# A change to a kernel

A Trainium2 kernel in raw Bass. Each change is traced through the code before it is run; then its result is given, and at the end why.

## The inputs

From the reference program:

~~~python
D_MODEL = 1024
BATCH = 1
SEQ = 256
DEPTH = 1
N_HEADS = 8
N_KV_HEADS = 2
HEAD_DIM = 64
WINDOW = 128
BLOCK = 128
ATTN_Q = N_HEADS * HEAD_DIM
ATTN_KV = N_KV_HEADS * HEAD_DIM
N_BUCKETS = 32
MAX_EXACT = N_BUCKETS // 2
MAX_DISTANCE = 128
GM_WIDTH = 512
GM_GROUPS = 4
GM_GROUP_DIM = GM_WIDTH // GM_GROUPS
GM_CHUNK = 128
IN_WIDTH = ATTN_Q + 2 * ATTN_KV + 2 * GM_WIDTH + 2 * D_MODEL
N_GROUPS = 4
EXPERTS_PER_GROUP = 8
N_EXPERTS = N_GROUPS * EXPERTS_PER_GROUP
TOP_K = 2
D_EXPERT = 512
MOE_BLOCK = 128
EPS = 1e-6
NEG = -1e30
DEPTH_2 = 2
CHUNK = 64
CONV_CH = 512
CONV_WIDTH = 3
GLA_HEADS = 4
GLA_DK = 64
GLA_DV = 128
GLA_KW = GLA_HEADS * GLA_DK
GLA_VW = GLA_HEADS * GLA_DV
GATE_RANK = 16
GATE_NORMALIZER = 16.0
GATE_LOG_MIN = -1.0
MIX_WIDTH = CONV_CH + GLA_VW
IN_WIDTH_2 = 3 * CONV_CH + 2 * GLA_KW + 2 * GLA_VW + GATE_RANK
D_FF = 2816
N_EXPERTS_2 = 8
D_FF_EXPERT = 2816
N_DENSE = (DEPTH_2 + 1) // 2
N_MOE = DEPTH_2 // 2
LN_EPS = 1e-5
RMS_EPS = 1e-6
def setup_inputs(seed=0):
    out = dict(first_inputs(seed))
    for name, value in second_inputs(seed + 1).items():
        if name != "x":
            out[name + "_2"] = value
    return out
def setup_inputs(seed=0):
    import zlib
    import numpy as np
    out = dict(_drawn_inputs(seed))
    spreads = {}
    factors = {'sinks': 4.456,
     'gm_ln_g': 3.038,
     'gm_ln_b': 2.764,
     'b_router_g': 8.0,
     'b_router_e': 3.885,
     'gk_b_2': 7.548,
     'gla_norm_w_2': 5.591}
    for name, (base, spread) in spreads.items():
        noise = np.random.default_rng([zlib.crc32(name.encode()), seed]).standard_normal(out[name].shape)
        drawn = base * np.exp(spread * noise) if base else spread * noise
        out[name] = jnp.asarray(drawn.astype(out[name].dtype))
    for name, factor in factors.items():
        out[name] = (out[name] * factor).astype(out[name].dtype)
    return out
~~~

## The kernel

This version passes the check below. Parts that the changes do not touch are left out, as marked.

~~~python
from contextlib import ExitStack
import math
import numpy as np
import concourse.bass as bass
from concourse import mybir
F32 = mybir.dt.float32
I32 = mybir.dt.int32
ALU = mybir.AluOpType
ACT = mybir.ActivationFunctionType
AX = mybir.AxisListType.X
P = 128
D = 1024
KD = D // P
T = 256
TT = T // P
# ... lines 16 to 19 left out
HEADS, HD, GROUP_HEADS = 8, 64, 4
POOL_HEADS = (6, 7)
ATTN_SCALE = HD ** -0.5
BUCKETS, MAX_EXACT, MAX_DISTANCE = 32, 16, 128
NEG = -1e30
RMS_EPS = 1e-6
# ... lines 26 to 34 left out
AW = 6 * D * 2 // (NE1 // 2)
CAP1, CAP2 = 64, 128
EPG1, EPG2 = SL // CAP1, SL // CAP2
GH, DK, DV, CK = 4, 64, 128, 64
GK_DIV, GK_MIN = 16.0, -1.0
ALPHA = 4.0 ** 0.25
SH1, SC1, G1, SH2, SC2, G2 = range(6)
SQ, SK, SV, SGU, SGV, SGA, SGB = 0, 512, 640, 768, 1280, 1792, 2816
def bucket_starts():
    n = np.arange(1, 4 * MAX_DISTANCE)
    large = MAX_EXACT + (np.log(n.astype(np.float32) / np.float32(MAX_EXACT))
                         / np.float32(math.log(MAX_DISTANCE / MAX_EXACT))
                         * np.float32(BUCKETS - MAX_EXACT)).astype(np.int32)
    bucket = np.where(n < MAX_EXACT, n, np.minimum(large, BUCKETS - 1))
    return [float(n[np.argmax(bucket >= b)]) for b in range(1, BUCKETS)]
class Count:
    def __init__(self, sem):
        self.sem, self.n = sem, 0
# ... lines 53 to 55 left out
    def take(self, dmas):
        i, s = self.seq, self.seq % SLOTS
        self.seq += 1
        self.loads[s] += 16 * dmas
        return s, self.loads[s], (i - SLOTS + 1 if i >= SLOTS else None)
    def loop(self, n, body):
        base, loads = self.seq, list(self.loads)
# ... lines 63 to 69 left out
def build(nc, a, out):
    with ExitStack() as ctx:
        def sb(name, shape, dt=F32):
            return ctx.enter_context(nc.sbuf_tensor(name, shape, dt))
        def sem(name):
            return ctx.enter_context(nc.semaphore(name))
# ... lines 76 to 78 left out
        tok = sb("tok", [P, TT, D])
        colsB = sb("colsB", [P, KD, P])
        gB = sb("gB", [P, 2, D])
        rowB = sb("rowB", [P, 2, D])
        arena = sb("arena", [P, 13824])
        ident = sb("ident", [P, P])
        triu = sb("triu", [P, P])
        chunk_triu = sb("chunk_triu", [P, P])
        chunk_tril = sb("chunk_tril", [P, P])
        colA = sb("colA", [P, 104])
# ... lines 89 to 91 left out
        scale_col = sb("scale_col", [P, KD])
        w_router = sb("w_router", [P, KD, 36])
        b_router = sb("b_router", [P, 36])
# ... lines 95 to 104 stand in the diff
        slot_of = sb("slot_of", [P, TT, NE1 + EPG1])
        chosen_by = sb("chosen_by", [P, TT, NE1])
        fits = sb("fits", [P, 2], I32)
        iota = sb("iota", [P, SL])
        ones = sb("ones", [P, P])
# ... lines 110 to 112 left out
        glnB = sb("glnB", [P, DV])
        def view(start, *shape):
            n = int(np.prod(shape))
            v = arena[:, start:start + n]
            if len(shape) == 2:
                v = v.rearrange("p (a b) -> p a b", a=shape[0])
            if len(shape) == 3:
                v = v.rearrange("p (a b c) -> p a b c", a=shape[0], b=shape[1])
            return v
        bias = view(0, HEADS, 384)
# ... lines 123 to 129 left out
        guT = view(8704, 4, T)
        gaT = view(9728, KD, T)
# ... lines 132 to 137 stand in the diff
        posrow = view(11904, T).bitcast(I32)
        relB = view(12160, BUCKETS * HEADS)
# ... lines 140 to 143 left out
        cbT = view(0, 4, T)
        ccT = view(1024, 4, T)
        ygT = view(1024, 4, T)
        zT = view(2048, 4, T + 2)
# ... lines 148 to 151 left out
        sg_tok = view(5640, TT, 512)
# ... lines 153 to 160 left out
        o_tok = view(11528, TT, 512)
        conv = view(11528, 4, T)
# ... lines 163 to 167 left out
        y_slot = view(5120, D)
        pick = view(6144, TT, SL)
        pickw = view(6400, TT, SL)
        pickT = view(6656, TT, P)
        ada_w = view(6912, KD, AW)
        ada_part = view(13056, AW)
        ps = ctx.enter_context(nc.psum_tensor("ps", [P, 8, CH], F32))
        ring_full = [sem(f"ring_full{i}") for i in range(SLOTS)]
        ring_free = sem("ring_free")
        v_full, v_free, a_full, a_free = sem("v_full"), sem("v_free"), sem("a_full"), sem("a_free")
# ... lines 178 to 189 stand in the diff
                 "probs_ready", "pT_ready", "ya_ready", "yb_ready", "merged_ready", "rows_used", "hT2_used",
                 "router_logits", "glow_ready", "gk_abs", "gk_exp1", "gk_ready", "gla_in", "gla_scores",
                 "states_ready", "o_normed", "mix_ready", "sink_ready", "dve_step", "layer_used", "x_ready", "ada_mac", "chosen_ready", "fits_ready")
        S = {s: Count(sem(s)) for s in names}
        H = {s: c.sem for s, c in S.items()}
# ... lines 195 to 198 left out
        def chunk_k(w, c0, c1):
            return w.rearrange("(k p) n -> p k n", p=P)[:, :, c0:c1]
        def slot(s, kt, cols):
            return ring[:, s, 0:kt * cols].rearrange("p (k n) -> p k n", k=kt)
# ... lines 203 to 208 left out
        MOE1_SEQ = 12 + 7 + 5
# ... lines 210 to 215 stand in the diff
            r = Ring()
            def load(parts):
                s, _, free = r.take(len(parts))
                if free is not None:
                    sp.wait_ge(ring_free, free)
                at = 0
                for src in parts:
                    kt, n = src.shape[1], src.shape[2]
                    sp.dma_start(ring[:, s, at:at + kt * n].rearrange("p (k n) -> p k n", k=kt), src)\
                      .then_inc(ring_full[s], 16)
                    at += kt * n
# ... lines 227 to 261 left out
            s, _, free = r.take(10)
            sp.wait_ge(ring_free, free)
            for half in range(2):
                q_src = w[:, half * 256:half * 256 + 256].rearrange("(k p) (j d) -> p j k d", p=P, d=HD)
                for j in range(4):
                    sp.dma_start(slot(s, KD, 768)[:, :, j * P + half * HD:j * P + half * HD + HD], q_src[:, j])\
                      .then_inc(ring_full[s], 16)
            sp.dma_start(slot(s, KD, 768)[:, :, 512:640], chunk_k(w, SK, SV)).then_inc(ring_full[s], 16)
# ... lines 270 to 278 stand in the diff
            for layer in range(2):
                w = a["w_in_2"][layer]
                for c0, c1 in C_IN2:
# ... lines 282 to 290 left out
            sp.wait_ge(stored, 16)
# ... lines 292 to 330 stand in the diff
            for b in range(BUCKETS):
                for i, h in enumerate(POOL_HEADS):
# ... lines 333 to 337 left out
                for i, h in enumerate(POOL_HEADS):
                    ins = pool.tensor_tensor(bias[:, h, :], bias[:, h, :], pool_add[i], ALU.add)
# ... lines 340 to 362 stand in the diff
            for layer in range(2):
# ... lines 364 to 370 stand in the diff
            def load(dst, src, s):
                act.dma_start(dst, src, allow_slow_non_contiguous=True).then_inc(s, 16)
# ... lines 373 to 399 left out
            def group():
                act.wait_ge(a_full, na[0] + 1)
                na[0] += 1
                return 4 + (na[0] - 1) % 4
# ... lines 404 to 456 left out
            for layer in range(2):
# ... lines 458 to 467 left out
                act.activation(enbT, ps[:, bank, :].rearrange("p (a b) -> p a b", a=2), ACT.Exp, scale=-1.0)\
# ... lines 469 to 474 stand in the diff
                    act.wait_ge(H["mix_ready"], 2)
# ... lines 476 to 487 left out
        def _(dve):
            nv, nf = [0], [0]
            def step(ins, name="dve_step", wait=True):
                c = S[name]
                c.n += 1
                ins.then_inc(c.sem, 1)
                if wait:
                    dve.wait_ge(c.sem, c.n)
                return ins
            def group():
                nf[0] += 1
                dve.wait_ge(v_full, nf[0])
                nv[0] += 1
                return (nv[0] - 1) % 4
            def freed(ins):
                ins.then_inc(v_free, 1)
            def freed_wait(ins):
                ins.then_inc(v_free, 1)
                dve.wait_ge(v_free, nv[0])
            def bank2(b):
# ... lines 508 to 515 stand in the diff
            step(dve.tensor_scalar(hi_r, posrow, 16, None, ALU.arith_shift_right))
# ... lines 517 to 528 left out
            step(dve.tensor_copy(relD[:, 0:HEADS], relB[:, 0:HEADS]), wait=False)
# ... lines 530 to 536 stand in the diff
            freed_wait(dve.tensor_copy(colB[:, :], ps[:, b, 0:96]))
            step(dve.tensor_copy(stat[:, 120:121], colA[:, 0:1]), "cols_ready")
            for t in range(2):
                b = group()
                freed_wait(dve.tensor_tensor(wsT[:, 2 * t:2 * t + 2, :], ps[:, b, 0:256].rearrange("p (a b) -> p a b", a=2),
# ... lines 542 to 547 left out
            with dve.Fori(0, 3) as h:
                for c in range(4):
                    dve.wait_ge(ring_full[c], h * 16 + 16)
                    w = slot(c, KD, CH)
                    for k in range(KD):
                        if k == 0:
                            ins = dve.tensor_scalar(ada_sum[c % 2], w[:, 0, :], csT[:, 0, 0:1], None, ALU.mult)
                        else:
                            ins = dve.scalar_tensor_tensor(out=ada_sum[c % 2], in0=w[:, k, :],
# ... lines 557 to 565 left out
            def gates(m, one):
                for g, s in enumerate((G1, G2)):
                    step(dve.tensor_copy(colsB[:, :, :], sec(s, m).unsqueeze(2).to_broadcast([P, KD, P])),
                         "gate_cols", wait=False)
                    for half in range(2):
                        b = group()
# ... lines 572 to 602 stand in the diff
            def rms(dst):
# ... lines 604 to 610 left out
            def transposed(scale, shift):
# ... lines 612 to 620 left out
                step(dve.memset(stat[:, 122:123], 0.0), "hT_ready", wait=False)
# ... lines 622 to 624 left out
            step(rms(tok), "tokens_normed", wait=False)
            step(dve.scalar_tensor_tensor(out=scale_col[:, :], in0=sec(SC1), scalar=1.0, in1=colA[:, 56:64],
# ... lines 627 to 632 stand in the diff
            b = group()
            freed(dve.tensor_copy(kT, ps[:, b, 0:T]))
# ... lines 635 to 637 left out
            step(dve.memset(stat[:, 123:124], 0.0), "qkv_ready", wait=False)
            def layer_norm(w, v, g, b, eps):
# ... lines 640 to 651 left out
                for t in range(TT):
                    step(dve.tensor_scalar(v[:, t, :], v[:, t, :], stat[:, 108 + 2 * t:109 + 2 * t],
# ... lines 654 to 668 stand in the diff
                step(dve.tensor_tensor(tok[:, t, 0:512].rearrange("p (a b) -> p a b", a=4), bank4(b), bsB[:, :, :], ALU.add))
                freed(dve.tensor_tensor(guT[:, :, t * P:(t + 1) * P], guT[:, :, t * P:(t + 1) * P],
# ... lines 671 to 677 stand in the diff
                h0 = 4 * g if g < 2 else 2 * (g - 2)
# ... lines 679 to 682 left out
                freed_wait(dve.scalar_tensor_tensor(out=pg, in0=ps[:, b, :].rearrange("p (a b) -> p a b", a=nh),
# ... lines 684 to 688 left out
            for blk in range(2):
# ... lines 690 to 695 stand in the diff
            for g in range(6):
# ... lines 697 to 701 left out
            for g in range(6):
                b = group()
                freed_wait(dve.tensor_copy(pT[:, g, :], ps[:, b, :]))
                step(dve.memset(stat[:, 126:127], 0.0), "pT_ready", wait=False)
            for blk in range(2):
                b = group()
# ... lines 708 to 726 stand in the diff
                                                      in1=tok[:, t, c0:c1], op0=ALU.mult, op1=ALU.add))
            gated_sum(0, 1.0, [(0, 512), (512, 1024)])
            step(rms(tok), "tokens_normed", wait=False)
# ... lines 730 to 787 left out
            def slots(layer, ne, cap, extra):
                for t in range(TT):
                    for half in range(2):
                        b = group()
# ... lines 792 to 797 stand in the diff
                place = slot_of[:, :, 0:ne]
                step(dve.tensor_scalar(place, ps[:, b, 0:2 * ne].rearrange("p (a b) -> p a b", a=2), 1.0, None, ALU.add))
                step(dve.tensor_tensor(place, place, chosen_by[:, :, 0:ne], ALU.mult))
# ... lines 801 to 809 stand in the diff
            dve.wait_ge(ada_step, 1)
            def ada_sums(i):
                dve.wait_ge(ada_full, i * 16 + 16)
                for k in range(KD):
                    if k == 0:
                        ins = dve.tensor_scalar(ada_part, ada_w[:, 0, :], csT[:, 1, 0:1], None, ALU.mult)
                    else:
                        ins = dve.scalar_tensor_tensor(out=ada_part, in0=ada_w[:, k, :], scalar=csT[:, 1, k:k + 1],
# ... lines 818 to 824 left out
            def unit(q, u, j, e, last, weight, seq, first):
# ... lines 826 to 831 left out
                if last:
                    dve.wait_ge(ring_free, seq + 1)
                    for t in range(TT):
                        for half in range(2):
# ... lines 836 to 838 left out
                            else:
                                ins = dve.scalar_tensor_tensor(out=dst, in0=ps[:, 2 * t + half, :], scalar=weight(t),
# ... lines 841 to 940 left out
            for layer in range(2):
# ... lines 942 to 954 left out
                for dst in (q2T, k2T, k_tok):
                    b = group()
                    freed_wait(dve.tensor_copy(dst, bank2(b)))
                for t in range(TT):
                    b = group()
                    freed_wait(dve.tensor_copy(v2[:, t, :], ps[:, b, :]))
# ... lines 961 to 976 stand in the diff
                step(dve.tensor_scalar(gkt, gk, -1.0, None, ALU.mult))
                step(dve.tensor_tensor(gku, gk, gkt, ALU.min), "gk_abs")
                dve.wait_ge(gk_e, layer + 1)
                step(dve.tensor_scalar(gku, gku, 1.0, None, ALU.add), "gk_exp1")
# ... lines 981 to 987 stand in the diff
                step(dve.tensor_tensor(k_tok, k_tok, er, ALU.mult), "gla_in")
                for par in range(2):
                    b = group()
# ... lines 991 to 996 stand in the diff
                        freed_wait(dve.tensor_copy(state[:, 0, :, :], ps[:, b, 0:2 * DV].rearrange("p (a b) -> p a b", a=2)))
                    else:
                        for f in range(2):
                            ins = dve.scalar_tensor_tensor(out=state[:, c, f, :], in0=state[:, c - 1, f, :],
                                                           scalar=ebT[:, f, c * CK + CK - 1:c * CK + CK],
# ... lines 1002 to 1028 stand in the diff
                    dve.wait_ge(got_rows, rows_got)
                    layer_norm(D, x, rowB[:, 0, :], rowB[:, 1, :], LN_EPS)
# ... lines 1031 to 1063 left out
        def _(pe):
# ... lines 1065 to 1067 left out
            def mm(*args, **kw):
                ins = pe.matmul(*args, **kw)
                if owed[0]:
                    ins.then_inc(ring_free, 1)
                    owed[0] = False
                    return None
                return ins
# ... lines 1075 to 1081 left out
            def free():
                assert not owed[0]
                owed[0] = True
            def gv_():
                if nv[0] >= 4:
                    pe.wait_ge(v_free, nv[0] - 3)
                nv[0] += 1
                return (nv[0] - 1) % 4
            def ga_():
                if na[0] >= 4:
                    pe.wait_ge(a_free, na[0] - 3)
                na[0] += 1
                return 4 + (na[0] - 1) % 4
            def take(dmas=1):
                s, full, _ = r.take(dmas)
                pe.wait_ge(ring_full[s], full)
                return s
            def transposes(src, n, rows_, bank, rid=P):
# ... lines 1100 to 1106 stand in the diff
            pe.wait_ge(got_spatial, 32)
            for t in range(2):
                transposes(lambda j: prob[:, 0, (2 * t + j) * P:(2 * t + j + 1) * P], 2, P, gv_()).then_inc(v_full, 1)
# ... lines 1110 to 1137 left out
            def feature_major(w, rhs, tiles, bank, cols=lambda f: f * P, kt=KD, m=P):
                for i, f in enumerate(tiles):
                    for k in range(kt):
                        last = mm(ps[0:m, bank, i * T:(i + 1) * T], w[:, k, cols(f):cols(f) + m], rhs(k),
                                         start=(k == 0), stop=(k == kt - 1))
                return last
# ... lines 1144 to 1148 left out
            def h_rhs(k):
                return hT[:, k, :]
# ... lines 1151 to 1156 stand in the diff
            gates(0)
            s = take(10)
            w = slot(s, KD, 768)
            for g in range(2):
                feature_major(w, h_rhs, (2 * g, 2 * g + 1), gv_()).then_inc(v_full, 1)
# ... lines 1162 to 1187 left out
            for g in range(6):
# ... lines 1189 to 1191 left out
                for i in range(nh):
                    hd = h0 + i
                    base, j = HD * (hd // GROUP_HEADS), hd % GROUP_HEADS
                    q0, keys = (0, P) if g < 2 else (P, T)
# ... lines 1196 to 1201 stand in the diff
            for blk in range(2):
                pe.wait_ge(H["pT_ready"], 2 + 4 * blk)
                bank = gv_()
                for hd in range(HEADS):
                    base, kv = HD * (hd % 2), hd // GROUP_HEADS
# ... lines 1207 to 1215 left out
                last.then_inc(v_full, 1)
            pe.wait_ge(H["ya_ready"], 1)
            for c in range(2):
                s = take()
                for g in range(2):
# ... lines 1221 to 1231 stand in the diff
                for t in range(TT):
                    token_major(lambda k, t: gaT[:, k, t * P:(t + 1) * P], slot(s, KD, CH), t, 0, CH, gv_())\
                        .then_inc(v_full, 1)
# ... lines 1235 to 1385 left out
            for layer in range(2):
# ... lines 1387 to 1451 left out
                for par in range(2):
                    base, bank = DK * par, gv_()
                    for t in range(TT):
                        for f in range(2):
                            at = (2 * t + f) * P
                            hd = 2 * f + par
                            last = mm(ps[:, bank, at:at + DV], scT[:, par, 2 * t + f, :],
                                      v2[:, t, hd * DV:(hd + 1) * DV], start=True, stop=False,
                                      skip_group_check=True)
                            for c in (2 * t, 2 * t + 1):
# ... lines 1462 to 1464 left out
                                last = mm(ps[ob:ob + CK, bank, at:at + DV],
                                          q2T[base:base + DK, f, c * CK:(c + 1) * CK],
# ... lines 1467 to 1477 stand in the diff
                                    slot(s, KD, c1 - c0), t, 0, c1 - c0, gv_()).then_inc(v_full, 1)
                    free()
# ... lines 1480 to 1482 left out
                if layer == 0:
# ... lines 1484 to 1487 left out
                    for j in range(U2):
                        s, full, _ = r.take(3)
# ... lines 1490 to 1520 left out
~~~

## The check

Each version is built for the chip and then run in the instruction-level simulator with its race detector on. The run must end, and the outputs must be finite and agree with the reference within bounds. A version can fail by a data race, a semaphore race, a deadlock, NaN or inf, wrong values, a read of memory that it has not written, or a refusal by the build. The simulator fills memory that was never written with NaN and refuses most reads of bytes that still belong to an earlier tile. The race detector takes semaphore waits and drains, with what follows from them, as order. Queue order serves between TensorE's matmuls and transposes, except in the row-tile case below; on another engine it does not order a compute instruction's write after an earlier compute instruction's read, whatever the distance. It also counts as data races, when nothing orders them, two engines on one PSUM bank and 32-partition quadrant, reads included; two matmuls from different row tiles of one tiling mode into one bank and quadrant; and two Pool instructions in which different Q7 cores both read or both write the same 16 partitions, the cores being counted from each operand's start partition. A wait on an engine's compute instruction covers its earlier compute instructions. Most reads of SBUF or PSUM bytes last written under another tensor's name are refused, padding included.

## Change 1, to the kernel above

~~~diff
--- before.py
+++ after.py
@@ -95,10 +95,10 @@
         w_router2 = sb("w_router2", [P, KD, NE2])
         poscol = sb("poscol", [P, TT], I32)
         relD = sb("relD", [P, BUCKETS * HEADS])
-        starts = sb("starts", [P, BUCKETS])
+        starts = sb("starts", [P, BUCKETS + 1])
         sinkB = sb("sinkB", [P, HEADS])
         stat = sb("stat", [P, 128])
-        newton = sb("newton", [P, 12])
+        newton = sb("newton", [P, 24])
         rt = sb("rt", [P, 320])
         rev = sb("rev", [P, 8])
         combine = sb("combine", [P, TT, NE1 + EPG1])
@@ -132,6 +132,7 @@
         gbT = view(11776, KD, T)
         dist = view(3584, 384)
         mask_v = view(3968, 384)
+        mask_w = view(13312, 384)
         pool_add = (view(4352, 384), view(4736, 384))
         ada_sum = (view(7680, CH), view(8192, CH))
         posf = view(10880, 4, T)
@@ -178,12 +179,13 @@
         PH = [{n: sem(f"{n}_{ph}") for n in ("gate_full", "up_full", "silu_done", "hid_ready", "y_free", "unit_full",
                                              "side_full", "side_free", "pick_ready")}
               for ph in ("moe1", "ffn", "moe2")]
-        bias_done, ada_full, ada_step = sem("bias_done"), sem("ada_full"), sem("ada_step")
+        ada_full, ada_step = sem("ada_full"), sem("ada_step")
         got_x, got_vec, got_pos, got_spatial, got_router, got_rows = (
             sem(s) for s in ("got_x", "got_vec", "got_pos", "got_spatial", "got_router", "got_rows"))
         got_layer = sem("got_layer")
         stored = sem("stored")
-        consts_step, consts_ready = sem("consts_step"), sem("consts_ready")
+        consts_step, first_consts, bias_started, consts_ready = (
+            sem(s) for s in ("consts_step", "first_consts", "bias_started", "consts_ready"))
         dist_ready, bias_pool, pool_step = sem("dist_ready"), sem("bias_pool"), sem("pool_step")
         act_step = sem("act_step")
         names = ("cols_ready", "gate_cols", "tokens_normed", "hT_ready", "qkv_ready", "vn_ready", "scores_ready",
@@ -210,6 +212,8 @@
         FFN_SEQ = MOE1_SEQ + NE1 * U1 + 9
         MOE2_SEQ = FFN_SEQ + U2 + 8
         C_IN2 = [(0, 512), (512, 1024), (1024, 1536), (1536, 2048), (2048, 2560), (2560, 3088)]
+        A_FIRST = 12
+        A_DECAYS = [A_FIRST + 8 * layer + 4 for layer in range(2)]
         W_OUT_CUTS = [[(0, 512), (512, 768), (768, 1024)], [(0, 512), (512, 1024)]]
         @block.sync
         def _(sp):
@@ -270,9 +274,9 @@
             sp.dma_start(slot(s, KD, 768)[:, :, 640:768], chunk_k(w, SV, SGU)).then_inc(ring_full[s], 16)
             for c in range(6):
                 load([chunk_k(w, SGU + c * CH, SGU + (c + 1) * CH)])
+            load([chunk_k(a["p_b"][0], 0, D)])
             for c in range(2):
                 load([chunk_k(a["p_a"][0], c * CH, (c + 1) * CH)])
-            load([chunk_k(a["p_b"][0], 0, D)])
             for c in range(2):
                 load([chunk_k(a["w_o"][0], c * CH, (c + 1) * CH)])
             load_experts(a["w_gate"][0], a["w_up"][0], a["w_down"][0], NE1, 2, U1, a["ada_w_2"])
@@ -292,39 +296,51 @@
         @block.gpsimd
         def _(pool):
             n = [0]
-            def const(ins, ready=False):
+            def const(ins, wait=True):
                 n[0] += 1
                 ins.then_inc(consts_step, 1)
-                pool.wait_ge(consts_step, n[0])
-            def pair(first, second):
-                for i, v in enumerate((first, second)):
-                    if v is not None:
-                        pool.dma_start(rowB[:, i, :], v.partition_broadcast(P)).then_inc(got_rows, 16)
+                if wait:
+                    pool.wait_ge(consts_step, n[0])
+            const(pool.memset(ident[:, :], 0.0))
+            const(pool.affine_select(out=ident[:, :], in_=ident[:, :], compare_op=ALU.not_equal, fill=1.0, base=0,
+                                     pattern=[[-1, P]], channel_multiplier=1), wait=False)
+            const(pool.memset(ones[:, :], 1.0), wait=False)
+            const(pool.memset(triu[:, :], 1.0))
+            const(pool.affine_select(out=triu[:, :], in_=triu[:, :], compare_op=ALU.is_ge, fill=0.0, base=0,
+                                     pattern=[[1, P]], channel_multiplier=-1))
+            pool.memset(stat[:, 117:118], 1.0).then_inc(first_consts, 1)
+            const(pool.iota(starts[:, 0:MAX_EXACT], [[1, MAX_EXACT]], base=0, channel_multiplier=0,
+                            allow_small_or_imprecise_dtypes=True))
+            const(pool.memset(starts[:, 0:1], -3e38), wait=False)
+            for b, s in enumerate(bucket_starts()[MAX_EXACT - 1:] + [3e38]):
+                const(pool.memset(starts[:, b + MAX_EXACT:b + MAX_EXACT + 1], s), wait=False)
+            const(pool.memset(bias[:, :, :], 0.0))
+            for h in range(HEADS):
+                for part in range(3):
+                    lo = part * P
+                    sign, base = (-1, 0) if part != 1 else (1, -1)
+                    const(pool.affine_select(out=bias[:, h, lo:lo + P], in_=bias[:, h, lo:lo + P],
+                                             compare_op=ALU.is_ge, fill=NEG, base=base,
+                                             pattern=[[sign, P]], channel_multiplier=-sign), wait=False)
+            pool.wait_ge(consts_step, n[0])
+            pool.memset(stat[:, 118:119], 1.0).then_inc(bias_started, 1)
             pool.dma_start(rowB[:, 0, 0:512], a["gm_ln_g"][0].partition_broadcast(P)).then_inc(got_rows, 16)
             pool.dma_start(rowB[:, 0, 512:1024], a["gm_ln_b"][0].partition_broadcast(P)).then_inc(got_rows, 16)
-            const(pool.memset(ident[:, :], 0.0))
-            const(pool.affine_select(out=ident[:, :], in_=ident[:, :], compare_op=ALU.not_equal, fill=1.0, base=0,
-                                     pattern=[[-1, P]], channel_multiplier=1))
-            for m in (triu, chunk_triu):
-                const(pool.memset(m[:, :], 1.0))
-                const(pool.affine_select(out=m[:, :], in_=m[:, :], compare_op=ALU.is_ge, fill=0.0, base=0,
-                                         pattern=[[1, P]], channel_multiplier=-1))
+            const(pool.memset(chunk_triu[:, :], 1.0))
+            const(pool.affine_select(out=chunk_triu[:, :], in_=chunk_triu[:, :], compare_op=ALU.is_ge, fill=0.0,
+                                     base=0, pattern=[[1, P]], channel_multiplier=-1))
             const(pool.memset(chunk_triu[0:CK, CK:P], 0.0))
             const(pool.memset(chunk_tril[:, :], 1.0))
             const(pool.affine_select(out=chunk_tril[:, :], in_=chunk_tril[:, :], compare_op=ALU.is_ge, fill=0.0,
                                      base=-1, pattern=[[-1, P]], channel_multiplier=1))
             const(pool.memset(chunk_tril[CK:P, 0:CK], 0.0))
-            const(pool.memset(ones[:, :], 1.0))
             const(pool.iota(iota[:, :], [[1, SL]], base=0, channel_multiplier=0, allow_small_or_imprecise_dtypes=True))
             const(pool.memset(strict[:, :], 1.0))
             const(pool.affine_select(out=strict[:, :], in_=strict[:, :], compare_op=ALU.is_ge, fill=0.0, base=-1,
                                      pattern=[[1, P]], channel_multiplier=-1))
             for i in range(8):
-                const(pool.memset(rev[:, i:i + 1], float(8 - i)))
-            const(pool.memset(starts[:, 0:1], -3e38))
-            for b, s in enumerate(bucket_starts()):
-                const(pool.memset(starts[:, b + 1:b + 2], s))
-            const(pool.memset(bias[:, 6:8, :], 0.0))
+                const(pool.memset(rev[:, i:i + 1], float(8 - i)), wait=False)
+            pool.wait_ge(consts_step, n[0])
             pool.memset(stat[:, 127:128], 1.0).then_inc(consts_ready, 1)
             pool.wait_ge(dist_ready, 1)
             k = 0
@@ -340,23 +356,7 @@
                 ins.then_inc(pool_step, 1)
                 k += 1
                 pool.wait_ge(pool_step, k)
-            for h in POOL_HEADS:
-                for part in range(3):
-                    lo = part * P
-                    sign, base = (-1, 0) if part != 1 else (1, -1)
-                    ins = pool.affine_select(out=bias[:, h, lo:lo + P], in_=bias[:, h, lo:lo + P],
-                                             compare_op=ALU.is_ge, fill=NEG, base=base,
-                                             pattern=[[sign, P]], channel_multiplier=-sign)
-            ins.then_inc(bias_pool, 1)
-            pool.wait_ge(bias_done, 1)
-            for h in range(6):
-                for part in range(3):
-                    lo = part * P
-                    sign, base = (-1, 0) if part != 1 else (1, -1)
-                    ins = pool.affine_select(out=bias[:, h, lo:lo + P], in_=bias[:, h, lo:lo + P],
-                                             compare_op=ALU.is_ge, fill=NEG, base=base,
-                                             pattern=[[sign, P]], channel_multiplier=-sign)
-            ins.then_inc(bias_pool, 1)
+            pool.memset(stat[:, 119:120], 0.0).then_inc(bias_pool, 1)
             pool.wait_ge(H["rows_used"], 1)
             pool.dma_start(rowB[:, 0, :], a["final_g"].partition_broadcast(P)).then_inc(got_rows, 16)
             used = 2
@@ -364,7 +364,8 @@
                 for one, two in ((a["ln1_g_2"][layer], a["ln1_b_2"][layer]),
                                  (a["ln2_g_2"][layer], a["ln2_b_2"][layer])):
                     pool.wait_ge(H["rows_used"], used)
-                    pair(one, two)
+                    for i, v in enumerate((one, two)):
+                        pool.dma_start(rowB[:, i, :], v.partition_broadcast(P)).then_inc(got_rows, 16)
                     used += 1
         @block.scalar
         def _(act):
@@ -469,6 +470,7 @@
                    .then_inc(a_free, 1)
                 bank = group()
                 act.activation(er, ps[:, bank, :].rearrange("p (a b) -> p a b", a=2), ACT.Exp).then_inc(a_free, 1)
+                na[0] += 4
                 if layer == 0:
                     act.wait_ge(H["layer_used"], 1)
                     load_layer(1)
@@ -508,8 +510,6 @@
                 return ps[:, b, :].rearrange("p (a b) -> p a b", a=2)
             def bank4(b):
                 return ps[:, b, :].rearrange("p (a b) -> p a b", a=4)
-            ones_wait = 1
-            dve.wait_ge(consts_ready, 1)
             dve.wait_ge(got_pos, 64)
             posi = posf[:, 0:2, :].bitcast(I32)
             hi_r, lo_r = posi[:, 0, :], posi[:, 1, :]
@@ -530,7 +530,6 @@
             step(dve.tensor_tensor(relD[:, HEADS:], relB[:, HEADS:], relB[:, 0:(BUCKETS - 1) * HEADS], ALU.subtract))
             dve.tensor_tensor(dist, dist, mask_v, ALU.add).then_inc(dist_ready, 1)
             dve.wait_ge(dist_ready, 1)
-            step(dve.memset(bias[:, 0:6, :], 0.0))
             b = group()
             freed(dve.tensor_copy(colA[:, :], ps[:, b, 0:104]))
             b = group()
@@ -572,31 +571,32 @@
                         freed_wait(dve.tensor_scalar(gB[:, g, half * CH:(half + 1) * CH], ps[:, b, :], one, None, ALU.add))
             def relative_bias(lo, hi):
                 base = S["dve_step"].n
+                def mask(bk, m):
+                    dve.tensor_scalar(m, dist, starts[:, bass.ds(bk, 1)], None, ALU.is_ge).then_inc(H["dve_step"], 1)
+                dve.tensor_scalar(mask_v, dist, starts[:, 4 * lo:4 * lo + 1], None, ALU.is_ge).then_inc(H["dve_step"], 1)
+                base += 1
                 with dve.Fori(0, hi - lo) as r_:
-                    n = 0
                     for i in range(4):
                         bk = r_ * 4 + (4 * lo + i)
-                        dve.tensor_scalar(mask_v, dist, starts[:, bass.ds(bk, 1)], None, ALU.is_ge)\
-                           .then_inc(H["dve_step"], 1)
-                        n += 1
-                        dve.wait_ge(H["dve_step"], r_ * 8 + (base + n))
+                        m, other = ((mask_v, mask_w), (mask_w, mask_v))[i % 2]
+                        dve.wait_ge(H["dve_step"], r_ * 8 + (base + 2 * i))
+                        mask(bk + 1, other)
                         for hd in range(6):
                             ins = dve.scalar_tensor_tensor(
-                                out=bias[:, hd, :], in0=mask_v, scalar=relD[:, bass.ds(bk * HEADS + hd, 1)],
+                                out=bias[:, hd, :], in0=m, scalar=relD[:, bass.ds(bk * HEADS + hd, 1)],
                                 in1=bias[:, hd, :], op0=ALU.mult, op1=ALU.add)
                         ins.then_inc(H["dve_step"], 1)
-                        n += 1
-                        dve.wait_ge(H["dve_step"], r_ * 8 + (base + n))
-                S["dve_step"].n += 8 * (hi - lo)
+                S["dve_step"].n = base + 8 * (hi - lo)
+                dve.wait_ge(H["dve_step"], S["dve_step"].n)
             rows_got = 0
             def rstd(dst, src, mul, eps):
                 n = src.shape[1]
-                v, bits, t = (newton[:, 4 * i:4 * i + n] for i in range(3))
+                v, bits, t = (newton[:, 8 * i:8 * i + n] for i in range(3))
                 step(dve.tensor_scalar(v, src, mul, eps, ALU.mult, ALU.add))
                 step(dve.tensor_scalar(bits.bitcast(I32), v.bitcast(I32), 1, None, ALU.arith_shift_right))
                 step(dve.tensor_scalar(dst.bitcast(I32), bits.bitcast(I32), -1.0, float(0x5f3759df),
                                        ALU.mult, ALU.add))
-                for _ in range(4):
+                for _ in range(3):
                     step(dve.tensor_tensor(t, dst, dst, ALU.mult))
                     step(dve.scalar_tensor_tensor(out=t, in0=t, scalar=-0.5, in1=v, op0=ALU.mult, op1=ALU.mult))
                     step(dve.scalar_tensor_tensor(out=dst, in0=t, scalar=1.5, in1=dst, op0=ALU.add, op1=ALU.mult))
@@ -627,6 +627,9 @@
                                           op0=ALU.add, op1=ALU.mult))
             transposed(scale_col, sec(SH1))
             gates(0, 0.0)
+            dve.wait_ge(bias_started, 1)
+            dve.wait_ge(consts_ready, 1)
+            relative_bias(0, 2)
             for g in range(2):
                 b = group()
                 freed(dve.tensor_copy(qT[:, 2 * g:2 * g + 2, :], bank2(b)))
@@ -654,15 +657,14 @@
                                            stat[:, 82 + t:83 + t], ALU.subtract, ALU.mult))
                     step(dve.tensor_tensor(v[:, t, :], v[:, t, :], g, ALU.mult))
                     step(dve.tensor_tensor(v[:, t, :], v[:, t, :], b, ALU.add))
-            relative_bias(0, 2)
+            relative_bias(2, 5)
             dve.wait_ge(a_free, 4)
             rows_got += 32
             dve.wait_ge(got_rows, rows_got)
             layer_norm(512, gv, rowB[:, 0, 0:512], rowB[:, 0, 512:1024], RMS_EPS)
             step(dve.memset(stat[:, 124:125], 0.0), "vn_ready")
             step(dve.memset(stat[:, 121:122], 0.0), "rows_used")
-            relative_bias(2, 8)
-            dve.memset(stat[:, 121:122], 0.0).then_inc(bias_done, 1)
+            relative_bias(5, 8)
             dve.wait_ge(got_spatial, 32)
             for t in range(TT):
                 b = group()
@@ -671,7 +673,7 @@
                                         tok[:, t, 0:512].rearrange("p (a b) -> p a b", a=4), ALU.mult))
             dve.wait_ge(v_free, nv[0])
             step(dve.memset(stat[:, 125:126], 0.0), "yb_ready", wait=False)
-            dve.wait_ge(bias_pool, 2)
+            dve.wait_ge(bias_pool, 1)
             for g in range(6):
                 nh = 4 if g < 2 else 2
                 w = CH // nh
@@ -690,6 +692,10 @@
                 ins = dve.tensor_tensor(stat[:, 48 + 8 * blk:56 + 8 * blk], sinkB[:, :],
                                         stat[:, 16 + 8 * blk:24 + 8 * blk], ALU.add)
             step(ins, "sink_ready")
+            dve.wait_ge(a_free, 12)
+            for g in range(4):
+                b = group()
+                freed(dve.tensor_tensor(gbT[:, 2 * g:2 * g + 2, :], gbT[:, 2 * g:2 * g + 2, :], bank2(b), ALU.mult))
             dve.wait_ge(sink_exp, 1)
             step(dve.tensor_tensor(stat[:, 32:48], stat[:, 32:48], stat[:, 64:80], ALU.add))
             step(dve.reciprocal(stat[:, 32:48], stat[:, 32:48]))
@@ -708,19 +714,25 @@
                 freed(dve.tensor_copy(yaT[:, :, blk * P:(blk + 1) * P], bank4(b)))
             dve.wait_ge(v_free, nv[0])
             step(dve.memset(stat[:, 120:121], 0.0), "ya_ready", wait=False)
-            dve.wait_ge(a_free, 12)
             for g in range(4):
                 b = group()
                 freed_wait(dve.tensor_tensor(gaT[:, 2 * g:2 * g + 2, :], gaT[:, 2 * g:2 * g + 2, :], bank2(b), ALU.mult))
-            for g in range(4):
-                b = group()
-                freed_wait(dve.tensor_tensor(gbT[:, 2 * g:2 * g + 2, :], gbT[:, 2 * g:2 * g + 2, :], bank2(b), ALU.mult))
                 ins = dve.tensor_tensor(gaT[:, 2 * g:2 * g + 2, :], gaT[:, 2 * g:2 * g + 2, :],
                                         gbT[:, 2 * g:2 * g + 2, :], ALU.add)
                 step(ins, "merged_ready")
-            def gated_sum(g, keep, cuts):
-                for c0, c1 in cuts:
+            def gated_sum(g, keep, cuts, a_groups=None):
+                for i, (c0, c1) in enumerate(cuts):
                     for t in range(TT):
+                        if a_groups is not None and i < 2:
+                            n = a_groups + 2 * i + t
+                            dve.wait_ge(a_full, n + 1)
+                            step(dve.tensor_tensor(tok[:, t, c0:c1], ps[:, 4 + n % 4, 0:c1 - c0], gB[:, g, c0:c1],
+                                                   ALU.mult))
+                            dve.scalar_tensor_tensor(out=x[:, t, c0:c1], in0=x[:, t, c0:c1], scalar=keep,
+                                                     in1=tok[:, t, c0:c1], op0=ALU.mult, op1=ALU.add)\
+                               .then_inc(a_free, 1)
+                            dve.wait_ge(a_free, n + 1)
+                            continue
                         b = group()
                         freed_wait(dve.tensor_tensor(tok[:, t, c0:c1], ps[:, b, 0:c1 - c0], gB[:, g, c0:c1], ALU.mult))
                         step(dve.scalar_tensor_tensor(out=x[:, t, c0:c1], in0=x[:, t, c0:c1], scalar=keep,
@@ -792,6 +804,9 @@
                         freed_wait(dve.tensor_copy(h_tok[:, t, half * CH:(half + 1) * CH], ps[:, b, :]))
                 step(dve.tensor_scalar(chosen_by[:, :, 0:ne], combine[:, :, 0:ne], 0.0, None, ALU.is_gt),
                      "chosen_ready")
+                step(dve.memset(tok[:, :, :], 0.0), wait=False)
+                step(dve.memset(y_slot, 0.0), wait=False)
+                step(dve.memset(pickT, 0.0), wait=False)
                 b = group()
                 step(dve.memset(slot_of[:, :, ne:ne + extra], -1.0), wait=False)
                 step(dve.memset(combine[:, :, ne:ne + extra], 0.0))
@@ -801,9 +816,7 @@
                 step(dve.tensor_scalar(place, place, -1.0, None, ALU.add))
                 freed_wait(dve.tensor_reduce(stat[:, 112:113], ps[:, b, 2 * ne:3 * ne], AX, ALU.max))
                 step(dve.tensor_scalar(fits[:, layer:layer + 1], stat[:, 112:113], float(cap), None, ALU.is_le))
-                step(dve.memset(tok[:, :, :], 0.0))
-                step(dve.memset(y_slot, 0.0))
-                step(dve.memset(pickT, 0.0), "fits_ready")
+                step(dve.memset(stat[:, 113:114], 0.0), "fits_ready")
             slots(0, NE1, CAP1, EPG1)
             step(dve.memset(stat[:, 120:121], 0.0), "mix_ready")
             dve.memset(ada_part[:, 0:1], 0.0).then_inc(ada_step, 1)
@@ -961,16 +974,6 @@
                 b = group()
                 freed_wait(dve.tensor_copy(glT, ps[0:16, b, 0:T]))
                 step(dve.memset(stat[:, 124:125], 0.0), "glow_ready", wait=False)
-                for c in range(4):
-                    for tap in range(3):
-                        w = colA[:, 80 + layer * 12 + tap * 4 + c:81 + layer * 12 + tap * 4 + c]
-                        src = zT[:, c, tap:tap + T]
-                        if tap == 0:
-                            step(dve.tensor_scalar(conv[:, c, :], src, w, None, ALU.mult))
-                        else:
-                            step(dve.scalar_tensor_tensor(out=conv[:, c, :], in0=src, scalar=w, in1=conv[:, c, :],
-                                                          op0=ALU.mult, op1=ALU.add))
-                step(dve.tensor_tensor(cbT, cbT, conv, ALU.mult))
                 b = group()
                 dve.wait_ge(got_layer, 48 * (layer + 1))
                 freed_wait(dve.tensor_tensor(gk, bank2(b), gkbB[:, :].unsqueeze(1).to_broadcast([P, 2, T]), ALU.add))
@@ -981,7 +984,18 @@
                 dve.wait_ge(gk_l, layer + 1)
                 step(dve.scalar_tensor_tensor(out=gk, in0=gk, scalar=0.0, in1=gku, op0=ALU.min, op1=ALU.subtract))
                 step(dve.tensor_scalar(gk, gk, 1.0 / GK_DIV, GK_MIN, ALU.mult, ALU.max), "gk_ready")
-                dve.wait_ge(a_free, 12 + 4 * (layer + 1))
+                for tap in range(3):
+                    for c in range(4):
+                        w = colA[:, 80 + layer * 12 + tap * 4 + c:81 + layer * 12 + tap * 4 + c]
+                        src = zT[:, c, tap:tap + T]
+                        if tap == 0:
+                            ins = dve.tensor_scalar(conv[:, c, :], src, w, None, ALU.mult)
+                        else:
+                            ins = dve.scalar_tensor_tensor(out=conv[:, c, :], in0=src, scalar=w, in1=conv[:, c, :],
+                                                           op0=ALU.mult, op1=ALU.add)
+                    step(ins)
+                step(dve.tensor_tensor(cbT, cbT, conv, ALU.mult))
+                dve.wait_ge(a_free, A_DECAYS[layer])
                 step(dve.scalar_tensor_tensor(out=q2T, in0=q2T, scalar=DK ** -0.5, in1=ebT, op0=ALU.mult, op1=ALU.mult),
                      wait=False)
                 step(dve.tensor_tensor(k2T, k2T, enbT, ALU.mult), wait=False)
@@ -991,6 +1005,8 @@
                     freed_wait(dve.tensor_tensor(scT[:, par, :, :], bank4(b),
                                                  chunk_triu[:, :].unsqueeze(1).to_broadcast([P, 4, P]), ALU.mult))
                 step(dve.memset(stat[:, 125:126], 0.0), "gla_scores", wait=False)
+                step(dve.tensor_tensor(sg_tok.rearrange("p t (a v) -> p (t a) v", v=DV), sg_tok.rearrange("p t (a v) -> p (t a) v", v=DV),
+                                       glnB[:, :].unsqueeze(1).to_broadcast([P, TT * GH, DV]), ALU.mult), wait=False)
                 for c in range(3):
                     b = group()
                     if c == 0:
@@ -1002,27 +1018,27 @@
                                                            in1=ps[:, b, f * DV:(f + 1) * DV], op0=ALU.mult, op1=ALU.add)
                         freed_wait(ins)
                 step(dve.memset(stat[:, 126:127], 0.0), "states_ready", wait=False)
-                dve.wait_ge(a_free, 12 + 4 * (layer + 1))
                 for par in range(2):
                     b = group()
                     freed_wait(dve.tensor_copy(
                         o_tok.rearrange("p t (f a v) -> p t f a v", a=2, v=DV)[:, :, :, par, :],
                         ps[:, b, :].rearrange("p (t f v) -> p t f v", t=2, f=2)))
-                for t in range(TT):
-                    o4 = o_tok[:, t, :].rearrange("p (a b) -> p a b", a=4)
-                    t4 = tok[:, t, 0:512].rearrange("p (a b) -> p a b", a=4)
-                    step(dve.tensor_tensor(t4, o4, o4, ALU.mult))
-                    step(dve.tensor_reduce(stat[:, 0:4], t4, AX, ALU.add))
-                    rstd(stat[:, 4:8], stat[:, 0:4], 1.0 / DV, RMS_EPS)
-                    step(dve.tensor_tensor(o4, o4, stat[:, 4:8].unsqueeze(2).to_broadcast([P, 4, DV]), ALU.mult))
-                    step(dve.tensor_tensor(o4, o4, glnB[:, :].unsqueeze(1).to_broadcast([P, 4, DV]), ALU.mult))
-                    step(dve.tensor_tensor(o_tok[:, t, :], o_tok[:, t, :], sg_tok[:, t, :], ALU.mult), "o_normed")
+                o8 = o_tok.rearrange("p t (a v) -> p (t a) v", v=DV)
+                t8 = tok[:, 0, :].rearrange("p (a v) -> p a v", v=DV)
+                step(dve.tensor_tensor(t8, o8, o8, ALU.mult))
+                step(dve.tensor_reduce(stat[:, 0:8], t8, AX, ALU.add))
+                rstd(stat[:, 8:16], stat[:, 0:8], 1.0 / DV, RMS_EPS)
+                step(dve.tensor_tensor(o_tok, o_tok, sg_tok, ALU.mult))
+                for t in range(TT):
+                    step(dve.tensor_tensor(o8[:, GH * t:GH * t + GH, :], o8[:, GH * t:GH * t + GH, :],
+                                           stat[:, 8 + GH * t:8 + GH * t + GH].unsqueeze(2).to_broadcast([P, GH, DV]),
+                                           ALU.mult), "o_normed", wait=False)
                 step(dve.memset(stat[:, 121:122], 0.0), "layer_used")
                 for t in range(TT):
                     b = group()
                     freed_wait(dve.tensor_copy(ygT[:, :, t * P:(t + 1) * P], bank4(b)))
                 step(dve.memset(stat[:, 120:121], 0.0), "ya_ready", wait=False)
-                gated_sum(0, ALPHA, W_OUT_CUTS[layer])
+                gated_sum(0, ALPHA, W_OUT_CUTS[layer], A_DECAYS[layer])
                 def norm_x():
                     nonlocal rows_got
                     rows_got += 32
@@ -1100,7 +1116,7 @@
                 for j in range(n):
                     last = tr(ps[0:P, bank, j * rows_:(j + 1) * rows_], src(j), ident[0:rid, 0:rid])
                 return last
-            pe.wait_ge(consts_ready, 1)
+            pe.wait_ge(first_consts, 1)
             pe.wait_ge(got_vec, 112)
             pe.transpose(ps[:, gv_(), 0:104], vecA, ident[0:104, 0:104]).then_inc(v_full, 1)
             pe.transpose(ps[:, gv_(), 0:96], vecB, ident[0:96, 0:96]).then_inc(v_full, 1)
@@ -1151,6 +1167,7 @@
             def h_lhs(k, t):
                 return hT[:, k, t * P:(t + 1) * P]
             ada()
+            pe.wait_ge(consts_ready, 1)
             pe.wait_ge(H["tokens_normed"], 1)
             token_transposes(tok)
             pe.wait_ge(H["hT_ready"], 1)
@@ -1196,6 +1213,11 @@
                     last = mm(ps[:, bank, i * keys:(i + 1) * keys], qT[base:base + HD, j, q0:q0 + P],
                                      kT[base:base + HD, 0:keys], start=True, stop=True)
                 last.then_inc(v_full, 1)
+            pe.wait_ge(H["yb_ready"], 1)
+            s = take()
+            for g in range(4):
+                feature_major(slot(s, 4, D), lambda k: guT[:, k, :], (2 * g, 2 * g + 1), gv_(), kt=4).then_inc(v_full, 1)
+            free()
             for g in range(6):
                 pe.wait_ge(H["probs_ready"], g + 1)
                 transposes(lambda j: prob[:, g, j * P:(j + 1) * P], 4, P, gv_()).then_inc(v_full, 1)
@@ -1221,11 +1243,6 @@
                     feature_major(slot(s, 4, CH), lambda k: yaT[:, k, :], (2 * g, 2 * g + 1), gv_(), kt=4)\
                         .then_inc(v_full, 1)
                 free()
-            pe.wait_ge(H["yb_ready"], 1)
-            s = take()
-            for g in range(4):
-                feature_major(slot(s, 4, D), lambda k: guT[:, k, :], (2 * g, 2 * g + 1), gv_(), kt=4).then_inc(v_full, 1)
-            free()
             pe.wait_ge(H["merged_ready"], 4)
             for c in range(2):
                 s = take()
@@ -1467,11 +1484,27 @@
                                           state[base:base + DK, c - 1, f, :], start=False, stop=True,
                                           skip_group_check=True)
                     last.then_inc(v_full, 1)
+                projected = []
+                for c0, c1 in W_OUT_CUTS[layer][:2]:
+                    s = take()
+                    for t in range(TT):
+                        bank = ga_()
+                        for k in range(4):
+                            mm(ps[:, bank, 0:c1 - c0], cbT[:, k, t * P:(t + 1) * P], slot(s, KD, c1 - c0)[:, k, :],
+                               start=(k == 0), stop=False, skip_group_check=True)
+                        projected.append((s, t, c1 - c0, bank))
                 for t in range(TT):
                     pe.wait_ge(H["o_normed"], 2 * layer + t + 1)
                     transposes(lambda j: o_tok[:, t, j * P:(j + 1) * P], 4, P, gv_()).then_inc(v_full, 1)
                 pe.wait_ge(H["ya_ready"], 2 + layer)
-                for c0, c1 in W_OUT_CUTS[layer]:
+                for s, t, n, bank in projected:
+                    for k in range(4):
+                        last = mm(ps[:, bank, 0:n], ygT[:, k, t * P:(t + 1) * P], slot(s, KD, n)[:, 4 + k, :],
+                                  start=False, stop=(k == 3), skip_group_check=True)
+                    last.then_inc(a_full, 1)
+                    if t == TT - 1:
+                        free()
+                for c0, c1 in W_OUT_CUTS[layer][2:]:
                     s = take()
                     for t in range(TT):
                         token_major(lambda k, t: (cbT if k < 4 else ygT)[:, k % 4, t * P:(t + 1) * P],
~~~

### Trace

1. Hunks in order.
 - `starts` grows to 33 columns and `newton` to 24; `mask_w = view(13312, 384)` is new in the arena.
 - `bias_done` goes; `first_consts` and `bias_started` come. `A_FIRST = 12`, `A_DECAYS = [16, 24]`.
 - SP loads `p_b` before `p_a`.
 - Pool: constants reordered, some without waits; bias zeroing and masking for all 8 heads moves to the front; the final affine_selects go.
 - ACT: `na[0] += 4` per layer.
 - DVE: the initial `consts_ready` wait and the bias memset go; `relative_bias` is software-pipelined over two masks; Newton drops to 3 rounds; `gbT` product moves ahead of the softmax sums; `gated_sum` takes ACT-side banks; the MoE zero memsets, convolution and `o_tok` normalisation move.
 - PE: starts on `first_consts`; `p_b` product moves; `w_out` is split into `cbT` and `ygT` halves in banks 4 to 7.

2. Arena space for `mask_w`: words 13312 to 13696, below 13824. `relB` is 12160 to 12416, `gbT` is 11776 to 13824 (KD*T = 2048). So `mask_w` lies inside `gbT`, in its tile k = 6 (13312 to 13568) and half of k = 7. Who writes `gbT`, and when? It holds the sigmoid/gate columns produced by ACT from the SGB projection, and PE's projections follow `hT_ready`. `relative_bias(0, 2)` runs before q; `(2, 5)` runs before `dve.wait_ge(a_free, 4)`; `(5, 8)` runs after `vn_ready` and before `yb_ready`. The last call still writes `mask_w`, while ACT writes `gbT` when the a-groups for SGB arrive.

3. The a-groups number 12 by `dve.wait_ge(a_free, 12)`: guT and gv take the first 4, then gaT 4 and gbT 4 (KD*T = 2048 columns is 4 banks). PE's `ga_` needs only `a_free >= na - 3`, which ACT itself supplies, so nothing in the printed text makes ACT wait for DVE's bias work. But is `a_free` 4 all of gu and gv? gu is 4*T = 1024, 2 banks; gv token-major is TT = 2 banks; total 4. Then ga 4 and gb 4 give 12, matching. The loads: `w_in` chunk loop `for c in range(6)` is SGU, SGV, SGA(2), SGB(2), ring slots freed by PE. ACT's gating lines (404 to 456) are left out.

4. Is there an ACT wait that delays `gbT`? In the old kernel `posf` (10880 to 11904), `posrow`, and `relB` also sit inside `gaT` (9728 to 11776) and `gbT`, but those are consumed before `dist_ready`, ahead of `tokens_normed`. `dist` (3584), `mask_v` (3968) and `pool_add` lie below `guT`, so the old masks never met `gbT`. `mask_w` is the first bias buffer inside `gbT` used after `hT_ready`. The old code therefore needed no ACT wait on the bias phase; the hidden lines could have one only on a semaphore shared with it.

5. Other semaphores that could order it: PE's `gbT` matmuls need `ring_full` and `a_free`. PE's v-groups: the q, k, v evacuations on DVE gate `gv_()`. With `relative_bias(0, 2)` before q, PE's take of q (2 groups), k (1), v (likely 1) uses banks after the gates groups; up to 4 may be outstanding, since `gv_` waits for `v_free >= nv - 3`. Thus q/k/v fit and PE goes on to the a-groups without DVE. Attention scores or the spatial product wait for `vn_ready`, but whether they come before or after SGB in PE order is in lines 1162 to 1187, left out. SP order places all six `w_in` chunks before `p_b`, so scores could stand between chunks, though `vn_ready` in the middle remains possible.

6. Suppose PE issued the spatial product before the SGA and SGB chunks. PE would wait for `vn_ready`, increments before `relative_bias(5, 8)`; DVE then runs 3 loop trips of 4 buckets with 6 ops of 384 columns each while PE and ACT proceed to `gbT`. Nothing after `vn_ready` orders ACT's `gbT` write after DVE's last `mask_w` access, unless PE's v-bank limit binds: the spatial product (2 groups) and scores (6 groups) are evacuated by DVE after `relative_bias(5, 8)`. If the scores preceded SGB, the fifth v-group would wait on DVE and the order would hold. The scores loop `for g in range(6)` prints directly before the new `p_b` block, and `vn_ready`-dependent groups are consumed by DVE as 2 spatial then 6 scores, so spatial precedes scores on PE. SGB would have to stand after at least 3 scores to be ordered; the printed scores loop runs straight into `wait_ge(H["yb_ready"], 1)`, with no projection after it. So SGB precedes the scores, with at most the 2 spatial groups before it.

7. Trip check on the values. ACT writes `gbT[:, 6:8, :]` in a-group 12 (covering 13312 to 13824). DVE in `relative_bias(5, 8)` writes `mask_w` at each `mask(bk + 1, mask_w)` and reads it as `m` for odd i. The first trip has bk = 20: `mask_v` is primed, `mask(21, mask_w)`; the last has bk = 31: `mask(32, mask_v)` reads `starts[:, 32]` = 3e38, which the Pool loop writes (b runs 0 to 16 for 17 values, columns 16 to 32). The indices hold, the memory does not: two engines write the same words and DVE's later gate product would read mask values in `gbT`.

8. Loop count: base + 2i per trip: priming gives one increment, the awaited value at i = 0 is base after `base += 1`, meaning the previous mask and accumulations are done. Each i adds 2 (mask, accumulation), 8 per trip; the final n is base + 8(hi - lo). Closes. Accumulations on distinct heads need no wait between them.

9. Bias order: masking with NEG first, then adding small biases keeps about -1e30. Pool adds `pool_add` to heads 6 and 7 after `dist_ready`; DVE starts after `bias_started`. `bias_pool` now follows the waited `pool_step`. Closes.

10. A-groups in layers: `A_DECAYS` 16 and 24; `w_out` takes groups 16 to 19, ACT skips 4, DVE reads bank 4 + n % 4 and frees each with a_free n + 1. DVE waits `a_full` n + 1, single incrementer PE. `cbT` is ready before `gla_in`, which PE awaits in hidden lines. `starts` reaches DVE after `consts_ready`. `p_b` order matches SP's. `start=False` on ygT finds bits set by the same bank's `cbT` group. Closes.

11. PE first uses `ident` and `ones` after `first_consts`, whose memset follows a waited later Pool step. Closes.

12. Weighing: the riskiest place is `mask_w` in `gbT`. An unseen ACT or PE wait could still order it, yet the old layout gave no cause for one. The detector would report an unordered DVE and ACT access at 13312 to 13696 before wrong values are compared. The forecast is a data race.

Verdict before the run: it fails with a data race (chance of passing: 30 in 100).

### Result

The version failed with a data race.

~~~text
RaceCondition: Single-core race (core 0)
WRITE(arena) without proper synchronization with prior op WRITE(arena) which is DVE instruction #371, but this WRITE is only synchronized with DVE instructions through #169.
Prior Instruction I-2762 : DVE TensorScalarPtr out=[dt.float32@arena_set+13312:[[13824, 128], [1, 384]]] in=[dt.float32@arena_set+3584:[[13824, 128], [1, 384]], dt.float32@starts_set:R[DVE_tmp_2769][[33, 128], [1, 1]]] op0=AluOpType.is_ge reverse0=False op1=AluOpType.bypass reverse1=False apply_transpose=False is_tensor_scalar_addr=False is_scalar_tensor_tensor=False is_tensor_tensor_scan=False negate_second_output=False  update:S[dve_step]++1
Current Instruction I-1306 : ACT Activation wait:S[a_full]>=12 out=[dt.float32@arena_set+13312:[[13824, 128], [1, 512]]] in=[dt.float32@ps_set+3584:[[4096, 128], [1, 512]], 0, 1, 0] func=ActivationFunctionType.Sigmoid  update:S[a_free]++1
~~~

## Trying a fix

Step 7 found it: `mask_w` at 13312 lies in the last two tiles of `gbT`. ACT's Sigmoid of a-group 12 (I-1306, `a_full` >= 12) writes 512 words there, ordered only after DVE #169, while the bias mask write I-2762 is DVE #371. One repair is to give `mask_w` words that are idle through `relative_bias(5, 8)`.

~~~diff
--- before.py
+++ after.py
@@ -133,5 +133,5 @@
         dist = view(3584, 384)
         mask_v = view(3968, 384)
-        mask_w = view(13312, 384)
+        mask_w = colsB[:, 0:3, :].rearrange("p a b -> p (a b)")
         pool_add = (view(4352, 384), view(4736, 384))
         ada_sum = (view(7680, CH), view(8192, CH))
~~~

`colsB[:, 0:3, :]` is 3 * 128 = 384 contiguous words and adds no space. `gates(0)` ends with DVE waits on `v_full`, so PE's reads of the columns are over before the first mask, and each `relative_bias` call ends in a wait, so the next gate write is ordered. A left-out use of `colsB` other than those reads by PE is unlikely. The larger risk is a later fault in the moved memsets, convolution or split `w_out`, which this run did not reach. Chance of passing: 71 in 100.

The patched version passed the check.

The pass confirms that moving the mask off `gbT` removes the race and that no second fault stops the check; the patched version was not run on a chip. The patch cures the fault: it adds no wait and gives up no overlap or other part of the change. The try's guess that left-out lines make no other use of `colsB` stays unproved: those lines are not printed, and the pass shows only that no use of `colsB` there clashes with the mask.

## Why change 1 failed

The deciding rule is in the check and its message: a write needs synchronisation with another engine's earlier write to the same words. Before the change, DVE's only bias mask was `mask_v`, at 3968 to 4352, outside `gbT`, so ACT's gate writes needed no order against it.

A chip is harmed too: the Trainium skill's architecture page calls unsynchronised concurrent access to one memory a real hazard. A mask overwritten before its accumulations read it would spoil the bias (not run).

The trace in hindsight. The forecast was right. Step 2 decided it by placing the new mask inside `gbT`; step 7 named the a-group that meets it. Recounted and found right: 13696 as the mask's end, group 12 in words 13312 to 13824, the three trips of `relative_bias(5, 8)` over buckets 20 to 31, and 3e38 in column 32 of `starts`.

Steps 3 to 6 rested on left-out PE and ACT lines; "v (likely 1)" was a guess. The message settles the doubt of step 4: ACT had no wait that covers the mask write. The patched version passed, so the closing counts of steps 8 to 11 met no contradiction in the run.

To carry over. When a change adds a scratch view at a fixed offset in a shared arena, list each view that overlaps its words, and find what orders every conflicting access through those views before the first use of the scratch or after its last.
